# Four-layer model trunk: hybrid attention, SwiGLU, state-space scan, expert mixture, final norm

A Trainium2 kernel in Tile, and a series of changes to it. Each change is traced through the code, then its result is given.

The kernel keeps 256 tokens of `x` in SBUF and runs four layers over them in turn: hybrid attention, a dense SwiGLU, a state-space layer and a mixture of eight experts, then a final norm. Weights arrive through `load` into `raw` tiles of the pools that `ring` walks; in most layers `split` then makes a high and a low F32R half, and `mm3` adds three products of such halves. TensorE accumulates in eight PSUM banks, four of tag `pa` and two each of `pb` and `pc`, which ScalarE and VectorE empty. Python generators interleave the steps of a layer, and the expert layer gathers tokens into fixed-capacity places, runs each expert in four chunks and adds the results back with `scatter`. Tile derives every semaphore and slot reuse from the tile accesses in code order; a `tc.If` block treats tokens beyond the capacity.

## The inputs

The reference program's inputs, by name, type and shape:

~~~text
x: float32 [1, 256, 1024]
c: float32 [1, 1024]
hyb_norm: float32 [1, 1024]
hyb_mod_w: float32 [1, 1024, 3072]
hyb_mod_b: float32 [1, 3072]
hyb_w_in: float32 [1, 1024, 2856]
gla_gk_up: float32 [1, 16, 256]
gla_gk_bias: float32 [1, 256]
gla_out_norm: float32 [1, 128]
nsa_cmp_pe: float32 [1, 2, 32, 64]
nsa_cmp_w1: float32 [1, 2, 2048, 256]
nsa_cmp_w2: float32 [1, 2, 256, 64]
hyb_w_out: float32 [1, 1024, 1024]
dense_norm: float32 [1, 1024]
dense_mod_w: float32 [1, 1024, 3072]
dense_mod_b: float32 [1, 3072]
dense_w_gu: float32 [1, 1024, 5632]
dense_w_down: float32 [1, 2816, 1024]
ssm_norm: float32 [1, 1024]
ssm_mod_w: float32 [1, 1024, 3072]
ssm_mod_b: float32 [1, 3072]
ssm_w_in: float32 [1, 1024, 5152]
ssm_conv_w: float32 [1, 4, 3072]
ssm_conv_b: float32 [1, 3072]
ssm_dt_bias: float32 [1, 32]
ssm_a_log: float32 [1, 32]
ssm_d: float32 [1, 32]
ssm_gate_norm: float32 [1, 2048]
ssm_w_out: float32 [1, 2048, 1024]
moe_norm: float32 [1, 1024]
moe_mod_w: float32 [1, 1024, 3072]
moe_mod_b: float32 [1, 3072]
moe_router: float32 [1, 1024, 8]
moe_w_gu: float32 [1, 8, 1024, 7168]
moe_w_down: float32 [1, 8, 3584, 1024]
final_norm: float32 [1024]
~~~

## The kernel

This version passes the check below. Parts that the changes do not touch are left out, as marked.

~~~python
from contextlib import ExitStack
import numpy as np
import concourse.bass as bass
import concourse.tile as tile
from concourse import mybir
from concourse._compat import with_exitstack
F32 = mybir.dt.float32
BF16 = mybir.dt.bfloat16
F32R = mybir.dt.float32r
I32 = mybir.dt.int32
AF = mybir.ActivationFunctionType
OP = mybir.AluOpType
AX = mybir.AxisListType
D, T, KD = 1024, 256, 8
EPS = 1e-6
NEG = -1e30
FD = 2816
FE = 3584
NE = 8
CHUNKS = (1024, 1024, 1024, 512)
NS = 32
NGS = (3, 2, 3, 2, 3, 2, 3, 2)
NG = max(NGS)
CAP = NG * NS
PLACE_RANK = (0, 4, 1, 5, 2, 6, 3, 7)
MODS = ("hyb", "dense", "ssm", "moe")
# ... lines 27 to 32 left out
_PC_ALL = _PC["gkb"][0]
# ... lines 34 to 40 left out
_CS_EARLY = _CS["gmask"][0]
SSM_ORDER = "m p c p c c c c p c c p c c c c p c c c p p c p c c c p c p c c c c c p c p c p c c p c c p c c c c c c c c t c c c c c c c c c c c"
HYB_ORDER = "c s c k s s S k m u u k 0 g b V S g 1 V b m S u g m V F F S m m F g g m g V m g g g F o g o m g V g o g g g S o"
def _consts():
    i = np.arange(128)
    c = np.zeros((128, _cs_w), np.float32)
    def put(n, a):
        s, w = _CS[n]
        a = np.asarray(a, np.float32)
        c[:a.shape[0], s:s + w] = a.reshape(a.shape[0], w)
# ... lines 51 to 54 left out
    put("iota", np.tile(i, (128, 1)))
    e = np.arange(8)
    put("eprev", np.tile((e[None, :] < e[:, None]).reshape(1, 64), (128, 1)))
    put("prank", np.tile(PLACE_RANK, (128, 1)))
    put("pcap", np.tile(np.array(NGS) * NS, (128, 1)))
# ... lines 60 to 86 left out
def _layout(v):
# ... lines 88 to 90 left out
    def cols(a):
        return a.reshape(-1, 128).T
    def ktile(w, n):
        return w.reshape(w.shape[0] // 128, 128, -1, n).transpose(2, 1, 0, 3)
    def chans(w):
        return ktile(w, 128).reshape(-1, 2, 128, 8, 128).transpose(0, 2, 1, 3, 4)
    pc = np.zeros((128, _pc_w), np.float32)
    def put(n, a):
        s, w = _PC[n]
        pc[:a.shape[0], s:s + w] = a.reshape(a.shape[0], w)
# ... lines 101 to 120 left out
    put("gon", np.tile(f["gla_out_norm"][0], (128, 1)))
# ... lines 122 to 153 left out
def trunk_kernel(ctx: ExitStack, tc: tile.TileContext, d: dict, out: bass.AP):
    nc = tc.nc
    V, S, G, PE = nc.vector, nc.scalar, nc.gpsimd, nc.tensor
    PSUM = bass.MemoryType.PSUM
    act = S.activation
    cst = ctx.enter_context(tc.tile_pool(name="cst", bufs=1))
    raw_p = ctx.enter_context(tc.tile_pool(name="raw", bufs=6))
    sm = ctx.enter_context(tc.tile_pool(name="sm", bufs=2))
    ps_p = ctx.enter_context(tc.tile_pool(name="ps", bufs=2, space=PSUM))
    def pbank(tag):
        return ps_p.tile([128, 512], F32, name=tag, bufs=4 if tag == "pa" else 2)
    x = cst.tile([128, 2, D], F32, name="x")
    cs = cst.tile([128, _CS_EARLY], F32, name="cs")
    pc = cst.tile([128, _PC_ALL], F32, name="pc")
    scb = cst.tile([128, D], F32, name="scb")
# ... lines 169 to 173 left out
    def P(n):
        s, w = _PC[n]
        return pc[:, s:s + w]
    def K(n):
        s, w = _CS[n]
        return cs[:, s:s + w]
    ident = K("ident")
    raws, hls = [(raw_p, 6)], []
    turn = {"raw": 0, "hl": 0}
    def ring(which):
        pools = raws if which == "raw" else hls
        i = turn[which] % sum(n for _, n in pools)
        turn[which] += 1
        for p, n in pools:
            if i < n:
                return p
            i -= n
    def load(ap):
        ap = ap.rearrange("p a b c -> p (a b c)") if len(ap.shape) == 4 else ap.rearrange("p a b -> p (a b)")
        r = ring("raw").tile([128, 2048], F32, name="raw")
        nc.sync.dma_start(r[:, :ap.shape[1]], ap)
        return r[:, :ap.shape[1]]
    hi_last, lo_last = [None], [None]
    def split(r, after=()):
        n = r.shape[1]
        p = ring("hl")
        hi = p.tile([128, 1024], F32R, name="wh")
        lo = p.tile([128, 1024], F32R, name="wl")
# ... lines 202 to 207 left out
    def halves(ap, after=()):
        r = load(ap)
        n = r.shape[1] // 2
        for j in range(2):
            yield split(r[:, j * n:(j + 1) * n], after)
    def by_k(w, n):
        return [t.rearrange("p (k n) -> p k n", k=n) for t in w]
    def mm3(ps, a, b, start, stop, **kw):
        PE.matmul(ps, a[0], b[0], start=start, stop=False, **kw)
        PE.matmul(ps, a[0], b[1], start=False, stop=False, **kw)
        return PE.matmul(ps, a[1], b[0], start=False, stop=stop, **kw)
    scT = cst.tile([128, 8], F32, name="scT")
    macc = {m: cst.tile([128, 24], F32, name="mac_" + m) for m in MODS}
    junk_p = ctx.enter_context(tc.tile_pool(name="junk", bufs=1))
    def mod_load(m, j0, j1):
        for j in range(j0, j1):
            r = load(d[m + "_mod"][j])
            for q in range(2):
                jk = junk_p.tile([128, D], BF16, name="junk")
                V.scalar_tensor_tensor(jk, r[:, q * D:(q + 1) * D], 1.0, scb, op0=OP.mult, op1=OP.mult,
                                       accum_out=macc[m][:, 2 * j + q:2 * j + q + 1])
    def mod_cols(m, ks=(0, KD)):
        k0, k1 = 2 * ks[0], 2 * ks[1]
        sh, sc = macc[m][:, k0:k1:2], macc[m][:, k0 + 1:k1:2]
        V.tensor_add(macc[m][:, k0:k1], macc[m][:, k0:k1], P(m + "_b")[:, k0:k1])
        V.scalar_tensor_tensor(sc, sc, 1.0, P(m + "_nw")[:, ks[0]:ks[1]], op0=OP.add, op1=OP.mult)
        return sc, sh
    def mod_gate(m, g=None):
        g = cst.tile([128, D], F32, name="gate") if g is None else g
# ... lines 237 to 270 left out
    def rsqrt_(v, shape, pool=None, names=("rsy", "rst")):
        y = (pool or sm).tile(shape, F32, name=names[0])
        t = (pool or sm).tile(shape, F32, name=names[1])
        act(t, v, AF.Ln)
        act(y, t, AF.Exp, scale=-0.5)
        V.tensor_mul(t, y, y)
        V.scalar_tensor_tensor(t, t, -0.5, v, op0=OP.mult, op1=OP.mult)
        V.scalar_tensor_tensor(y, t, 1.5, y, op0=OP.add, op1=OP.mult)
        return y
    def exp_ln_after(ins):
        with tc.issue_after(ins.ins):
            S.preload_act_table_set("natural_log_exp_and_others")
    xss = [cst.tile([128, 1], F32, name=f"xss{i}") for i in range(4)]
    def x_square(b, hf):
        jk = junk_p.tile([128, D], BF16, name="junk")
        return act(jk[:, :512], x[:, b, hf * 512:(hf + 1) * 512], AF.Square, scale=D ** -0.5,
                   accum_out=xss[2 * b + hf])
    def x_rstd(b):
        v, t, y = (sm.tile([128, 1], F32, name=n) for n in ("xv", "rst", "rsy"))
        V.scalar_tensor_tensor(v, xss[2 * b], EPS, xss[2 * b + 1], op0=OP.add, op1=OP.add)
        act(t, v, AF.Ln)
        ex_last[0] = act(y, t, AF.Exp, scale=-0.5)
        V.scalar_tensor_tensor(t, y, v, y, op0=OP.mult, op1=OP.mult)
        rs_last[0] = V.scalar_tensor_tensor(y, t, -3.0, y, op0=OP.add, op1=OP.mult)
        return y
    ax = ctx.enter_context(ExitStack())
    hls.append((ax.enter_context(tc.tile_pool(name="hl", bufs=4)), 4))
    act_p = ax.enter_context(tc.tile_pool(name="act", bufs=1))
    def hpair():
        return (act_p.tile([128, KD, T], F32R, name="hh"), act_p.tile([128, KD, T], F32R, name="hl"))
    def split_act(hi, lo, ps, A=None, B=None, on_act=False):
# ... lines 302 to 306 left out
        f = sm.tile(list(ps.shape), F32, name="hf")
# ... lines 308 to 312 left out
    def x_diag(b, y):
        dg = sm.tile([128, 128], F32, name="dg")
        ins = V.tensor_scalar(dg, ident, y, -0.5, op0=OP.mult, op1=OP.mult)
        return dg, ins
# ... lines 317 to 325 left out
    def norm_h(m, dg):
        A, B = mod_cols(m)
        h = hpair()
        norm_T(dg, lambda k, ps: split_act(h[0][:, k], h[1][:, k], ps, A[:, k:k + 1], B[:, k:k + 1], k % 2))
        return h
    def proj_ch(h, w, ps, m=128):
        w3 = by_k(w, KD)
        for k in range(KD):
            mm3(ps, [t[:, k] for t in w3], [h[0][:, k], h[1][:, k]], k == 0, k == KD - 1)
    def proj_pair(h, ap):
        ps = pbank("pb")
        for j, w in enumerate(halves(ap)):
            proj_ch(h, w, ps[:, j * T:(j + 1) * T])
        return ps
    proj_last = [None]
    def proj_first(h, aps, after):
# ... lines 342 to 346 left out
        return pss
    def out_proj(act1, w, pa, first, last, banks=range(4)):
        for i in banks:
            b, hf = divmod(i, 2)
            mm3(pa[i], [t[:, b * 128:(b + 1) * 128] for t in act1],
                [t[:, hf * 512:hf * 512 + 512] for t in w], first, last)
    def out_last(acts, ws, pa, gate, diag=True, then=None):
        dg = []
        rs.clear()
        for i in range(4):
            b, hf = divmod(i, 2)
            for j, (a, w) in enumerate(zip(acts, ws)):
                out_proj(a, w, pa, False, j == len(acts) - 1, (i,))
            if then and i:
                then(*divmod(i - 1, 2))
            t = sm.tile([128, 512], F32, name="res", bufs=1)
            s = slice(hf * 512, hf * 512 + 512)
            V.tensor_mul(t, pa[i], gate[:, s])
            V.tensor_add(x[:, b, s], x[:, b, s], t)
            x_square(b, hf)
            if hf:
                y = x_rstd(b)
                t, ins = x_diag(b, y) if diag else (None, rs_last[0])
                dg.append((y, t))
                rs.append(rs_last[0])
        if then:
            then(1, 1)
        return dg, [(ins,)] * 4
    def resets(pool, p, n, c, name="resets"):
        t = pool.tile([p, n], BF16, name=name)
        G.memset(t, 1.0)
        G.memset(t.rearrange("p (a b) -> p a b", b=c)[:, :, 0:1], 0.0)
        return t
    def neg_softplus(pool, xt, shape, names=("sp_e", "sp_l", "sp_t")):
        e = pool.tile(shape, F32, name=names[0])
        l = pool.tile(shape, F32, name=names[1])
# ... lines 383 to 385 left out
        t = pool.tile(shape, F32, name=names[2])
# ... lines 387 to 400 left out
    with ExitStack() as hx:
        hp = hx.enter_context(tc.tile_pool(name="hyb", bufs=1))
        hw = hx.enter_context(tc.tile_pool(name="hybw", bufs=2))
        hc = hp.tile([128, _cs_w - _CS_EARLY], F32, name="hc")
        ph = hp.tile([128, _pc_w - _PC_ALL], F32, name="ph")
        def PH(n):
            s, w = _PC[n]
            return ph[:, s - _PC_ALL:s - _PC_ALL + w]
        def KH(n):
            s, w = _CS[n]
            return hc[:, s - _CS_EARLY:s - _CS_EARLY + w]
        xnT = [hp.tile([128, 4, T], F32, name=n) for n in ("mbh", "mbl")]
        def keep(k, ps):
            if k % 2:
                S.copy(xnT[k // 4][:, k % 4], ps)
            else:
                V.tensor_copy(xnT[k // 4][:, k % 4], ps)
# ... lines 418 to 420 left out
        for k in range(KD):
            mod_load("hyb", k, k + 1)
            A, B = mod_cols("hyb", (k, k + 1))
# ... lines 424 to 433 left out
        cmpT = hp.tile([128, 2, T], F32, name="cmpT")
        kT = hp.tile([128, 2, T], F32, name="kT")
        qbT = hp.tile([128, 4, T], F32, name="qbT")
        qa = hp.tile([128, 2, T], F32, name="qa")
        ka = hp.tile([128, 2, T], F32, name="ka")
# ... lines 439 to 444 left out
        vtok = hp.tile([128, 2, 256], F32, name="vtok")
        sig = hp.tile([128, 2, 24], F32, name="sig")
        lrT = hp.tile([16, T], F32, name="lrT")
        va = hp.tile([128, 2, 512], F32, name="va")
        ra = hp.tile([128, 2, 512], F32, name="ra")
        def chan(c):
            ps = pbank("pa")
            for j, w in enumerate(halves(d["w_ch"][c])):
                proj_ch(h, w, ps[:, j * T:(j + 1) * T])
            t, sc = dsts[c]
            act(f2(t), ps, AF.Copy, scale=sc)
# ... lines 456 to 483 left out
        kcT = hp.tile([128, 15], F32, name="kcT")
        vcb = hp.tile([128, 4, 128], F32, name="vcb")
        dup = KH("dup").rearrange("p (g m) -> p g m", g=2)
        cw2 = PH("cw2").rearrange("p (a t n) -> p a t n", a=2, t=2)
        blk = hp.tile([128, 16, 2, 16], F32, name="blk")
        G.memset(blk, 0.0)
        def compress(a):
            w1 = [load(d["cw1"][a, e]).rearrange("p (j n) -> p j n", j=8) for e in range(2)]
            pd = pbank("pc")
            for g in range(2):
                PE.matmul(pd[:, g * T:(g + 1) * T], dup[:, g], cmpT[:, a], start=True, stop=True)
                sh = hw.tile([128, T], F32, name="sh")
# ... lines 496 to 508 left out
            part = hw.tile([128, 256], F32, name="sh")
# ... lines 510 to 514 left out
            xs = hw.tile([128, 64], F32, name="gx")
            u = hw.tile([128, 64], F32, name="gu")
# ... lines 517 to 532 left out
            else:
                vc = hw.tile([128, 128], F32, name="vc", bufs=1)
# ... lines 535 to 543 left out
        cpT = hp.tile([128, T], F32, name="cpT")
        def cmp_branch():
# ... lines 546 to 551 left out
            cp = hp.tile([128, 16, 16], F32, name="cp")
# ... lines 553 to 557 left out
            cm = hp.tile([128, 16], F32, name="cm")
# ... lines 559 to 575 left out
        def scores(r):
            pr = [[hw.tile([128, 2, 128 * (q + 1)], F32, name=f"pr{q}{g}") for g in range(2)] for q in range(2)]
            nm = hw.tile([128, 2, 2, 2], F32, name="nm")
            sd = hw.tile([128, 2, 2, 2], F32, name="sd")
# ... lines 580 to 599 left out
        def values(pr, po):
            for a in range(2):
                tT = []
                for g in range(2):
# ... lines 604 to 607 left out
                    tT.append(hw.tile([128, 384], F32, name="tT"))
# ... lines 609 to 615 left out
        def all_scores():
            for r in range(4):
                prs.append(scores(r))
                yield
        def all_values():
            for r in range(4):
                pos_.append(pbank("pa"))
                values(prs[r], pos_[r])
                yield
        def finish():
            for r in range(4):
                PE.matmul(pos_[r][:, :T], vcb[:, r], cpT, start=False, stop=True, skip_group_check=True)
                split_act(mb[0][:, r], mb[1][:, r], pos_[r][:, :T])
                yield
# ... lines 630 to 638 left out
        def gla():
# ... lines 640 to 644 left out
            gx = hw.tile([128, 512], F32, name="glx", bufs=1)
# ... lines 646 to 650 left out
            cum = hp.tile([128, 8, 64], F32, name="sp_t")
            V.tensor_tensor_scan(f2(cum), resets(hp, 128, 512, 64), gx, 0.0, op0=OP.mult, op1=OP.add)
            eb = hp.tile([128, 2, T], F32, name="eb")
            ex = hp.tile([128, 512], F32, name="sp_e")
            act(f2(eb), f2(cum), AF.Exp, scale=1.0 / 16)
            act(ex, f2(cum), AF.Exp, scale=-1.0 / 16)
            en = hp.tile([128, 8, 64], F32, name="sp_l")
# ... lines 658 to 669 left out
            kt = hp.tile([128, 2, 2, 128], F32, name="kt")
            S.copy(kt.rearrange("p b t n -> p (b t n)"), pkt)
            yield
            st = [None] + [hp.tile([128, 2, 128], F32, name=f"st{n}") for n in range(1, 4)]
# ... lines 674 to 690 left out
            gss = hp.tile([128, 8], F32, name="gss")
            og = ra.rearrange("p b (h v) -> p b h v", h=4)
            for b in range(2):
                bs = slice(b * 128, (b + 1) * 128)
                at = hw.tile([128, 2, 2, 128], F32, name="at", bufs=1)
# ... lines 696 to 702 left out
                for p in range(2):
# ... lines 704 to 707 left out
                    for t in range(2):
# ... lines 709 to 715 left out
                        jk = junk_p.tile([128, D], BF16, name="junk")
# ... lines 717 to 732 left out
        gate = cst.tile([128, D], F32, name="gate")
        def mods():
# ... lines 735 to 739 left out
            for c in range(4):
                if c in (0, 3):
                    mod_load("dense", 2 * c, 2 * c + 2)
                else:
                    mod_sum(*mod_part("dense", c, hw.tile([128, 512], F32, name="at", bufs=1)))
                yield
        def consts():
            nc.sync.dma_start(hc, d["cs"][:, _CS_EARLY:])
            yield
            nc.sync.dma_start(ph, d["pc"][:, _PC_ALL:])
        mb = [hp.tile([128, 4, T], F32R, name=n) for n in ("mbh", "mbl")]
        steps = dict(c=consts(), s=toks(d["w_sm"], sm_done, 16), k=compress(0), u=compress(1), b=cmp_branch(), S=all_scores(),
                     V=all_values(), F=finish(), g=gla(), m=mods(), o=out_nsa())
        for st_ in HYB_ORDER.split():
            if st_.isdigit():
                chan(int(st_))
            else:
                next(steps[st_], None)
        for gen in steps.values():
            for _ in gen:
                pass
        ws = [w for i in range(2) for w in halves(d["w_out"][i])]
        dgs, after = out_last([(ma[0][:, k], ma[1][:, k]) for k in range(4)], ws, pa, gate)
        dgs = [g[1] for g in dgs]
    raws.append((ctx.enter_context(tc.tile_pool(name="raw2", bufs=3, side="right")), 3))
    late = ctx.enter_context(tc.tile_pool(name="late", bufs=1, side="right"))
    px = ctx.enter_context(ExitStack())
    part_p = px.enter_context(tc.tile_pool(name="part", bufs=2))
    parts = [mod_part("dense", c, part_p.tile([128, 512], F32, name="part")) for c in (4, 5)]
    h = norm_h("dense", dgs)
    with ExitStack() as dx:
        dp = dx.enter_context(tc.tile_pool(name="dns", bufs=3))
        last = [None]
        def swiglu(g, u):
            sg = dp.tile([128, T], F32, name="sg")
            last[0] = act(sg, g, AF.Silu)
            a = dp.tile([128, T], F32, name="a")
            V.tensor_mul(a, sg, u)
            ah = dp.tile([128, T], F32R, name="ah", bufs=6)
            al = dp.tile([128, T], F32R, name="al", bufs=6)
            S.copy(ah, a)
            V.tensor_sub(al, a, ah.bitcast(F32))
            return ah, al
        def gate_up(f):
            ps = proj_pair(h, d["d_gu"][f])
            return swiglu(ps[:, :T], ps[:, T:])
        pss = proj_first(h, [d["d_gu"][0], d["d_gu"][1]], after)
        gate = cst.tile([128, D], F32, name="gate")
# ... lines 788 to 791 left out
        acts += [gate_up(2), gate_up(3)]
        pa = [pbank("pa") for _ in range(4)]
        for j in range(9):
            for q, w in enumerate(halves(d["d_dn"][j])):
                out_proj(acts[2 * j + q], w, pa, j == 0 and q == 0, False)
            for f in (2 * j + 4, 2 * j + 5):
                if f < 22:
                    acts.append(gate_up(f))
            if j < 8:
                mod_load(*(("ssm", 3 * j, 3 * j + 3) if j < 4 else ("moe", 2 * j - 8, 2 * j - 6)))
        fw = scb
        nc.sync.dma_start(fw, bass.AP(tensor=d["fnorm"].tensor, offset=d["fnorm"].offset, ap=[[0, 128], [1, D]]))
        exp_ln_after(last[0])
        ws = [w for j in (9, 10) for w in halves(d["d_dn"][j])]
        dgs, after = out_last(acts[18:], ws, pa, gate)
        dgs = [g[1] for g in dgs]
    parts = [mod_part("moe", c, part_p.tile([128, 512], F32, name="part")) for c in (4, 5)]
    h = norm_h("ssm", dgs)
    with ExitStack() as sx:
        sy = sx.enter_context(tc.tile_pool(name="ssmy", bufs=3))
        sp = sx.enter_context(tc.tile_pool(name="ssm", bufs=1))
        sw = sx.enter_context(tc.tile_pool(name="ssmw", bufs=2))
        pdt = pbank("pb")
        proj_ch(h, split(load(d["s_dt"])), pdt[:32, :T], 32)
        dx_ = sw.tile([32, T], F32, name="sq")
        act(dx_, pdt[:32, :T], AF.Identity, bias=P("dtb")[:32])
        l = neg_softplus(sw, dx_, [32, T], ("fo", "fo", "seg"))
        dtv = sw.tile([32, T], F32, name="sq")
        V.scalar_tensor_tensor(dtv, dx_, 0.0, l, op0=OP.max, op1=OP.add)
        ea = sp.tile([32, 1], F32, name="ea")
        act(ea, P("alog")[:32], AF.Exp)
        V.tensor_scalar(dx_, dtv, ea, -1.0, op0=OP.mult, op1=OP.mult)
        cum = sw.tile([32, T], F32, name="fo")
        V.tensor_tensor_scan(cum, resets(sw, 32, T, 128, "seg"), dx_, 0.0, op0=OP.mult, op1=OP.add)
        dr = sx.enter_context(tc.tile_pool(name="dr", bufs=1, space=bass.MemoryType.DRAM)).tile([32, T], F32, name="dr")
        S.dma_start(dr, cum)
        dtd = sw.tile([32, 128], F32, name="ms", bufs=1)
        act(dtd, cum[:, :128], AF.Exp, bias=cum[:, 127:128], scale=-1.0)
        V.tensor_mul(dtd, dtd, dtv[:, :128])
        pk = pbank("pc")
        for i, s in enumerate((dtv[:, :128], dtv[:, 128:], cum[:, :128], cum[:, 128:], dtd)):
            PE.transpose(pk[:, 32 * i:32 * i + 32], s, ident[:32, :32])
        tk = sp.tile([128, 5, 32], F32, name="tk")
        S.copy(tk.rearrange("p a h -> p (a h)"), pk[:, :160])
        cw = P("cw").rearrange("p (c k) -> p c k", k=4)
        def conv(acc, ps, c):
            act(acc, ps, AF.Identity, bias=P("cb")[:, c:c + 1], scale=cw[:, c, 3:4])
            for i in (1, 2, 3):
                V.scalar_tensor_tensor(acc[:, i:], ps[:, :T - i], cw[:, c, 3 - i:4 - i], acc[:, i:],
                                       op0=OP.mult, op1=OP.add)
        xz = {}
        def s_proj(g):
            xbc = sw.tile([128, 6, T], F32, name="xbc")
            zs = sw.tile([128, 4, T], F32, name="zs", bufs=1)
            xz[g] = xbc, zs
            cs_ = (16 + g, 20 + g, 4 * g, 4 * g + 1, 4 * g + 2, 4 * g + 3)
            for i in range(3):
                if g == 0 and i < 2:
                    if i == 0:
                        pss = proj_first(h, [d["s_in"][0], d["s_in"][1]], after)
                    pq = [pss[2 * i][:, :T], pss[2 * i + 1][:, :T]]
                else:
                    ps = pbank("pa")
                    for j, w in enumerate(halves(d["s_in"][5 * g + i])):
                        proj_ch(h, w, ps[:, j * T:(j + 1) * T])
# ... lines 857 to 861 left out
            for i in range(2):
                ps = pbank("pa")
                pz.append(ps)
                for j, w in enumerate(halves(d["s_in"][5 * g + 3 + i])):
                    proj_ch(h, w, ps[:, j * T:(j + 1) * T])
# ... lines 867 to 873 left out
        def s_core(g):
            xbc, zs = xz[g]
            bT, cT, xT = xbc[:, 0], xbc[:, 1], xbc[:, 2:]
            pcb = pbank("pc")
            PE.matmul(pcb[:, :T], bT[:, :128], cT, start=True, stop=True)
            PE.matmul(pcb[:, T:T + 128], bT[:, 128:], cT[:, 128:], start=True, stop=True)
            cbm = sw.tile([128, 3, 128], F32, name="cbm", bufs=1)
            V.tensor_mul(cbm[:, 0], pcb[:, :128], tri)
            V.tensor_mul(cbm[:, 1], pcb[:, T:T + 128], tri)
            S.copy(cbm[:, 2], pcb[:, 128:T])
            xd = sw.tile([128, 3, 512], F32, name="xd", bufs=1)
            def x_tok(c):
                px = pbank("pc")
                for j in range(4):
                    PE.transpose(px[:, j * 128:(j + 1) * 128], xT[:, j, c * 128:(c + 1) * 128], ident)
                for o_, i in ((c, c),) + (((2, 4),) if c == 0 else ()):
                    V.tensor_mul(xd[:, o_].rearrange("p (h n) -> p h n", h=8),
                                 px.rearrange("p (h n) -> p h n", h=8),
                                 tk[:, i, 8 * g:8 * g + 8, None].to_broadcast([128, 8, 64]))
            cb = load(dr[8 * g:8 * g + 8].rearrange("h n -> (h n)")[None, :].to_broadcast([128, 8 * T])[:, None, :])
            def cums(j):
                return cb[:, 2 * j * T:2 * (j + 1) * T]
            y = xT
            pcu = cums(0)
            x_tok(0)
            x_tok(1)
            yield
            for j in range(4):
                h0 = 8 * g + 2 * j
                sg = sw.tile([128, 2, 2, 128], F32, name="seg")
                for e in range(2):
                    for c in range(2):
                        act(sg[:, e, c], pcu[:, e * T + c * 128:e * T + (c + 1) * 128], AF.Relu,
                            bias=tk[:, 2 + c, h0 + e:h0 + e + 1], scale=-1.0)
                fo = sw.tile([128, 2, 128], F32, name="fo")
                act(fo, pcu.rearrange("p (e n) -> p e n", e=2)[:, :, 128:], AF.Exp)
                act(sg, sg, AF.Exp, scale=-1.0)
                if j < 3:
                    pcu = cums(j + 1)
                V.tensor_mul(sg.rearrange("p e c n -> p e (c n)"), sg.rearrange("p e c n -> p e (c n)"),
                             cbm[:, 0:2].rearrange("p c n -> p (c n)")[:, None, :].to_broadcast([128, 2, 256]))
                V.tensor_mul(fo, fo, cbm[:, 2:3].to_broadcast([128, 2, 128]))
                yield
                py = pbank("pc")
                for e in range(2):
                    o_, cc = slice(64 * e, 64 * e + 64), slice(128 * j + 64 * e, 128 * j + 64 * e + 64)
                    PE.matmul(py[o_, :128], xd[:, 0, cc], sg[:, e, 0], start=True, stop=True)
                    PE.matmul(py[o_, 128:T], xd[:, 1, cc], sg[:, e, 1], start=True, stop=False)
                    PE.matmul(py[o_, 128:T], xd[:, 2, cc], fo[:, e], start=False, stop=True)
                V.scalar_tensor_tensor(y[:, j], xT[:, j], P("dsk")[:, 4 * g + j:4 * g + j + 1], py[:, :T],
                                       op0=OP.mult, op1=OP.add)
                V.tensor_mul(y[:, j], y[:, j], zs[:, j])
                yield
            yt = sy.tile([128, 4, T], F32, name="y") if g < 3 else sw.tile([128, 4, T], F32, name="zs", bufs=1)
            act(yt, y, AF.Square)
            pms = pbank("pc")
            for j in range(4):
                PE.matmul(pms[32 * j:32 * j + 32, :T], K("ones")[:, :32], yt[:, j], start=True, stop=True)
            ms = sw.tile([128, T], F32, name="ms", bufs=1)
            S.copy(ms, pms[:, :T])
            yield
            pms = pbank("pc")
            PE.matmul(pms[:, :T], K("sel32")[:, :1].to_broadcast([128, 128]), ms, start=True, stop=True)
            V.tensor_scalar(ms, pms[:, :T], 1.0 / 512, EPS, op0=OP.mult, op1=OP.add)
            ry = rsqrt_(ms, [128, T], sw, ("sq", "sq"))
# ... lines 939 to 949 left out
        def y_split(g):
            p, n, b = ((sy, "yl", 2), (sy, "yl", 2), (sw, "xbc", 2), (sy, "y", 3))[g]
            yl.append(p.tile([128, 4, T], F32R, name=n, bufs=b))
            S.copy(yh[g], ys[g])
            V.tensor_sub(yl[g], ys[g], yh[g].bitcast(F32))
# ... lines 955 to 964 left out
        gate = cst.tile([128, D], F32, name="gate")
        def mods():
            for p in parts:
                mod_sum(*p)
            yield
            mod_gate("ssm", gate)
        br = cst.tile([128, 8], F32, name="br")
        ra = cst.tile([128, KD, 8], F32, name="ra")
        A, B = mod_cols("moe")
        def router():
            V.tensor_scalar(fw, fw, -0.5, None, op0=OP.mult)
            V.tensor_scalar(A, A, -0.5, None, op0=OP.mult)
            r3 = P("router").rearrange("p (k e) -> p k e", k=KD)
            V.tensor_mul(ra, r3, A[:, :, None].to_broadcast([128, KD, 8]))
            rb = sw.tile([128, KD, 8], F32, name="ms", bufs=1)
            V.tensor_mul(rb, r3, B[:, :, None].to_broadcast([128, KD, 8]))
            V.tensor_reduce(br, rb.rearrange("p k e -> p e k"), axis=AX.X, op=OP.add)
            pbr = pbank("pc")
            PE.matmul(pbr[:, :8], K("ones"), br, start=True, stop=True)
            S.copy(br, pbr[:, :8])
            yield
        steps = dict(p=(t for g in range(1, 4) for t in s_proj(g)), c=(t for g in range(4) for t in s_core(g)),
# ... lines 987 to 993 left out
        ws = [w for j in (6, 7) for w in halves(d["s_out"][j])]
        pl = [pbank("pc") for _ in range(2)]
        xT = act_p.tile([128, 2, KD, 128], F32, name="hh")
        copied = [None]
        def logits(b, hf):
            ps = pbank("pb")
            ks = range(4 * hf, 4 * hf + 4)
            for q, k in enumerate(ks):
                PE.transpose(ps[:, q * 128:(q + 1) * 128], x[:, b, k * 128:(k + 1) * 128], ident)
            copied[0] = (V.tensor_copy if b and hf else S.copy)(
                xT[:, b, 4 * hf:4 * hf + 4].rearrange("p k n -> p (k n)"), ps)
            for k in ks:
                PE.matmul(pl[b][:, :128].rearrange("p (a e) -> p a e", e=8), xT[:, b, k],
                          ra[:, k, None, :].to_broadcast([128, 16, 8]), start=k == 0, stop=k == KD - 1)
        dgs, _ = out_last([(yh[3][:, i], yl[3][:, i]) for i in range(4)], ws, pa, gate, False, logits)
    px.close()
    ax.close()
    raws.append((ctx.enter_context(tc.tile_pool(name="raw3", bufs=7, side="right")), 7))
    with ExitStack() as mx:
        mp = mx.enter_context(tc.tile_pool(name="moe", bufs=1))
        mw = mx.enter_context(tc.tile_pool(name="moew", bufs=2))
        L, rk, mk, mr, po_ = (late.tile([128, 2, 8], F32, name=n) for n in ("L", "rk", "mk", "mr", "po_"))
        c1, c2 = (late.tile([128, 8, 8], F32, name=n) for n in ("c1", "c2"))
        iota = K("iota")
        pg0 = [pbank("pb") for _ in range(2)]
        s0 = mp.tile([128, 2, CAP], F32, name="s0")
        rx = mp.tile([128, 2], F32, name="rx")
        pp = pbank("pa")
        pw = pbank("pa")
        def run_on(after):
            with tc.issue_after(after.ins):
                return PE.matmul(pw, ident, cs[:, :512], start=True, stop=True)
        for b in range(2):
            V.scalar_tensor_tensor(L[:, b], pl[b][:, :8], dgs[b][0], br, op0=OP.mult, op1=OP.add)
            Li = L[:, b, :, None].to_broadcast([128, 8, 8])
            Lj = L[:, b, None, :].to_broadcast([128, 8, 8])
            V.tensor_tensor(c1, Lj, Li, op=OP.is_gt)
            V.tensor_tensor(c2, Lj, Li, op=OP.is_ge)
# ... lines 1032 to 1035 left out
            if b == 0:
                w0 = PE.matmul(pp[:, 8:16], K("ones"), mk[:, 0], start=True, stop=False)
            run_on(w0)
            V.tensor_scalar(mr[:, b], rk[:, b], 1.5, dgs[b][0], op0=OP.is_lt, op1=OP.mult)
# ... lines 1040 to 1046 left out
        gx = mp.tile([128, 4, KD, CAP], F32, name="gx")
        gs = mp.tile([128, NE, 2], F32, name="gs")
        mkp, pop, gep = (mp.tile([128, 2, 8], F32, name=n) for n in ("mkp", "pop", "gep"))
        ge = mp.tile([128, 2, 8], F32, name="ge")
# ... lines 1051 to 1057 left out
        xc = mp.tile([128, 2, D], F32, name="xc")
        def slots(places):
            m_, p_ = (mk, po_) if places == (0,) else (mkp, pop)
            sl = mw.tile([128, 2, 5 * NS], F32, name="sl", bufs=1)
# ... lines 1062 to 1067 left out
        def gather(places):
            sl, off = slots(places)
            W = off[-1]
            sr = mw.tile([128, 2, 5 * NS], F32, name="sr", bufs=1)
            for b in range(2):
                V.tensor_scalar(sr[:, b, :W], sl[:, b, :W], rx[:, b:b + 1], None, op0=OP.mult)
            for k in range(KD):
                if k % 2 == 0:
                    yield
                pgx = pbank("pc")
                for b in range(2):
                    PE.matmul(pgx[:, :W], xc[:, b, k * 128:(k + 1) * 128], sr[:, b, :W], start=b == 0, stop=b == 1)
                for i, e in enumerate(places):
                    src, dst = pgx[:, off[i]:off[i + 1]], gx[:, e % 4, k, :NGS[e] * NS]
                    if (k + i) % 2:
                        act(dst, src, AF.Identity, bias=B[:, k:k + 1], scale=A[:, k:k + 1])
                    else:
                        V.tensor_scalar(dst, src, A[:, k:k + 1], B[:, k:k + 1], op0=OP.mult, op1=OP.add)
            yield
            back(places, sl, off)
        def back(places, sl, off):
            quads = [(i, e, q) for i, e in enumerate(places) for q in range(-(-NGS[e] // 2))]
            stT = mw.tile([128, len(quads), 2, 2, 128], F32R, name="stT", padded_shape=[128, 3, 2, 2, 128])
# ... lines 1091 to 1112 left out
        def strips(ps, parts, start, stop):
            for j, (lhs, rhs) in enumerate(parts):
                up_last[0] = PE.matmul(ps[32 * j:32 * j + 32, :rhs.shape[1]], lhs, rhs, start=start, stop=stop)
        expert = [0] * NE
        def weights(e, w, *at):
            if e == 0:
                return w[(0,) + at]
            return w[(bass.ds(expert[e], 1),) + at].rearrange("a p k n -> p a k n")
# ... lines 1121 to 1133 left out
        def turn_a(e, a, w):
            at = mw.tile([128, 2 * NG, 128], F32, name="at", bufs=1)
            m = w // 128
            todo = [(r, q) for r in range(NGS[e]) for q in range(m)]
            for i in range(0, len(todo), 4):
                pt_ = pbank("pc")
                n = len(todo[i:i + 4])
                for j, (r, q) in enumerate(todo[i:i + 4]):
                    PE.transpose(pt_[:, j * 128:(j + 1) * 128], a[:, r, q * 128:(q + 1) * 128], ident)
                (V.tensor_copy if i else S.copy)(at[:, i:i + n].rearrange("p a n -> p (a n)"), pt_[:, :n * 128])
            return at
        def down(e, c, at, py):
            m = CHUNKS[c] // 512
            n = NGS[e]
            def part(blk, f, r, h):
                j, f_ = divmod(f, m)
                o_ = f % 2 * D + h * 512
                return at[:, r * m + f_, 32 * j:32 * j + 32], blk[:, o_:o_ + 512]
            for i in range(2 * m):
                blk = load(weights(e, d["e_dn"], 4 * c + i))
                for f in (2 * i, 2 * i + 1):
                    strips(py[0], [part(blk, f, r, h) for r in range(2) for h in range(2)],
                           c == 0 and f == 0, c == 3 and f == 4 * m - 1)
                if n == 3:
                    strips(py[1], [part(blk, f, 2, h) for f in (2 * i, 2 * i + 1) for h in range(2)],
                           c == 0 and i == 0, c == 3 and i == 2 * m - 1)
        def scaled(e, py):
            yh, yl = (mw.tile([128, 2, 512], F32R, name=n, bufs=1) for n in ("yh", "yl"))
            for q, p in enumerate(py):
                V.scalar_tensor_tensor(y_, p, gs[:, e, q:q + 1], gate2, op0=OP.mult, op1=OP.mult)
                S.copy(yh[:, q], y_)
                V.tensor_sub(yl[:, q], y_, yh[:, q].bitcast(F32))
            return yh, yl
        def scatter(e, y, h):
            n = -(-NGS[e] // 2)
            ds = slice(h * 512, h * 512 + 512)
            pso = [pbank("pc") for _ in range(2)]
            for b in range(2):
                for i, (q, p) in enumerate((q, p) for q in range(n) for p in y):
                    PE.matmul(pso[b], at_place[e, q][:, h, b], p[:, q], start=i == 0, stop=i == 2 * n - 1)
                V.tensor_add(x[:, b, ds], x[:, b, ds], pso[b])
# ... lines 1175 to 1177 left out
        f0 = mp.tile([128, 2, 8], F32, name="f0")
        f1 = mp.tile([128, 2, 8], F32, name="f1")
        V.tensor_scalar(f0, rk, 0.0, None, op0=OP.is_equal)
        V.tensor_scalar(f1, rk, 1.0, None, op0=OP.is_equal)
        v0 = mp.tile([128, 4, 2], F32, name="v0")
        tm = mp.tile([128, 2, 8], F32, name="tm")
# ... lines 1184 to 1196 left out
        nt = mp.tile([128, 8], F32, name="nt")
        V.tensor_copy(nt, pn[:, :8])
        exc = mp.tile([128, 8], F32, name="exc")
# ... lines 1200 to 1211 left out
        ids = mp.tile([128, 8], I32, name="ids")
        V.tensor_copy(ids, nt)
        for t_, tp in ((po_, pop), (mk, mkp), (ge, gep)):
            for b in range(2):
                V.tensor_mul(c1, c2, t_[:, b, None, :].to_broadcast([128, 8, 8]))
                V.tensor_reduce(tp[:, b], c1, axis=AX.X, op=OP.add)
        capx = mp.tile([128, 8], F32, name="capx")
        V.tensor_mul(c1, c2, K("pcap")[:, :, None].to_broadcast([128, 8, 8]))
        V.tensor_reduce(capx, c1.rearrange("p i j -> p j i"), axis=AX.X, op=OP.add)
        V.tensor_sub(exc, exc, capx)
        mxc = mp.tile([128, 1], F32, name="mxc")
        V.tensor_reduce(mxc, exc, axis=AX.X, op=OP.max)
        V.tensor_scalar(mxc, mxc, 0.0, None, op0=OP.max)
        mxi = mp.tile([128, 1], I32, name="mxi")
        V.tensor_copy(mxi, mxc)
        both = cst.tile([128, D], F32, name="gate")
        gate2, y_ = both[:, :512], both[:, 512:]
        def moe_gate():
            V.tensor_add(macc["moe"][:, 16:], macc["moe"][:, 16:], P("moe_b")[:, 16:])
            ps = pbank("pc")
            for q in range(4):
                for j in range(4):
                    k = 16 + 4 * (j % 2) + q
                    PE.matmul(ps[32 * j:32 * j + 32, q * 128:(q + 1) * 128],
                              macc["moe"][:, k:k + 1].to_broadcast([128, 32]), ident, start=True, stop=True)
            S.copy(gate2, ps)
        prev = y = None
        for e in range(NE):
            nxt = gather(tuple(range(e + 1, min(e + 3, NE)))) if e % 2 == 0 else iter(())
            if e:
                expert[e] = nc.values_load(ids[0:1, e:e + 1], engines=[mybir.EngineType.SP], min_val=0, max_val=NE - 1)
            for c in range(len(CHUNKS)):
                w = CHUNKS[c] // 4
                up = gate_up(e, c)
                pg = next(up)
                if prev:
                    at = turn_a(prev[0], prev[2], CHUNKS[prev[1]] // 4)
                if y is not None:
                    next(up)
                    scatter(y[0], y[1], 1)
                    y = None
                for i, _ in enumerate(up):
                    if i == 2 and (e, c) != (0, 0):
                        next(nxt, None)
                sg = mw.tile([128, NG, 256], F32, name="sg", bufs=1)
                for r in range(NGS[e]):
                    last = act(sg[:, r, :w], pg[r][:, :w], AF.Silu)
                    V.tensor_mul(sg[:, r, :w], sg[:, r, :w], pg[r][:, w:2 * w])
                if (e, c) == (0, 0):
                    with tc.issue_after(up_last[0].ins):
                        moe_gate()
                        for b in range(2):
                            S.copy(xc[:, b], x[:, b])
                        back((0,), *slots((0,)))
                else:
                    next(nxt, None)
                if prev:
                    pe_, pc_, _, py_ = prev
                    down(pe_, pc_, at, py_)
                    if pc_ == len(CHUNKS) - 1:
                        y = pe_, scaled(pe_, py_)
                        scatter(pe_, y[1], 0)
                if c == 0:
                    py = [pbank("pb") for _ in range(-(-NGS[e] // 2))]
                prev = e, c, sg, py
            for _ in nxt:
                pass
        exp_ln_after(last)
        down(NE - 1, len(CHUNKS) - 1, turn_a(NE - 1, sg, w), py)
        y = scaled(NE - 1, py)
        for h in range(2):
            scatter(NE - 1, y, h)
        def final():
            xf = ring("raw").tile([128, 2048], F32, name="raw").rearrange("p (b n) -> p b n", b=2)
            h0, h1 = slice(0, 512), slice(512, D)
            for b in range(2):
                G.tensor_mul(xf[:, b, h0], x[:, b, h0], fw[:, h0])
            x_square(0, 0)
            x_square(1, 0)
            x_square(0, 1)
            y = [x_rstd(0)]
            jk = mw.tile([128, 512], F32, name="sg", bufs=1)
            V.scalar_tensor_tensor(jk, x[:, 1, h1], 1.0 / D, x[:, 1, h1], op0=OP.mult, op1=OP.mult,
                                   accum_out=xss[3])
            y.append(x_rstd(1))
            for b in range(2):
                V.scalar_tensor_tensor(xf[:, b, h1], x[:, b, h1], y[b], fw[:, h1], op0=OP.mult, op1=OP.mult)
                with tc.issue_after(ex_last[0].ins):
                    act(xf[:, b, h0], xf[:, b, h0], AF.Copy, scale=y[b])
                for s in (h1, h0):
                    nc.sync.dma_start(out[0, b * 128:(b + 1) * 128, s], xf[:, b, s])
        final()
        nmax = nc.values_load(mxi[0:1, 0:1], min_val=0, max_val=T)
        with tc.If(nmax > 0):
            for b in range(2):
                V.tensor_sub(po_[:, b], po_[:, b], capx)
            gate = cst.tile([128, D], F32, name="gate")
            for h_ in range(2):
                ps = pbank("pc")
                for q in range(4):
                    k = 4 * h_ + q
                    PE.matmul(ps[:, q * 128:(q + 1) * 128], macc["moe"][:, 16 + k:17 + k].to_broadcast([128, 128]),
                              ident, start=True, stop=True)
                S.copy(gate[:, h_ * 512:(h_ + 1) * 512], ps)
            with tc.For_i(0, NE, 1) as e:
                for base in (0, 128):
                    s2 = mw.tile([128, 2, 128], F32, name="sl", bufs=1)
                    s2r = mw.tile([128, 2, 128], F32, name="sr", bufs=1)
                    s2t = mw.tile([128, 2, 128], F32, name="yh", bufs=1)
# ... lines 1321 to 1325 left out
                    for k in range(KD):
                        ks = slice(k * 128, (k + 1) * 128)
                        pgx = pbank("pc")
                        for b in range(2):
# ... lines 1330 to 1332 left out
                    for b in range(2):
                        PE.transpose(pst[:, b * 128:(b + 1) * 128], s2[:, b], ident)
                    S.copy(s2t.rearrange("p b n -> p (b n)"), pst[:, :256])
                    pgt = pbank("pc")
                    for b in range(2):
# ... lines 1338 to 1340 left out
                    for f0 in range(0, FE, 512):
# ... lines 1342 to 1354 left out
                        sg = mw.tile([128, 512], F32, name="sg", bufs=1)
# ... lines 1356 to 1363 left out
                        at = mw.tile([128, 512], F32, name="at", bufs=1)
# ... lines 1365 to 1372 left out
                    for n in range(2):
                        ns = slice(n * 512, (n + 1) * 512)
                        yo = mw.tile([128, 512], F32, name="yl", bufs=1)
# ... lines 1376 to 1384 left out
def kernel(**inputs):
# ... lines 1386 to 1389 left out
    aps = {k: nc.dram_tensor(f"in_{k}_dram", a.shape, mybir.dt.from_np(a.dtype), kind="ExternalInput").ap()
           for k, a in arrays.items()}
    out = nc.dram_tensor("out_0_dram", (1, T, D), F32, kind="ExternalOutput").ap()
# ... lines 1393 to 1397 left out
~~~

## The check

Each version is built for the chip and then run in the instruction-level simulator with its race detector on. The run must end, and the outputs must be finite and agree with the reference within bounds. A version can fail by a data race (a PSUM bank conflict among them), a semaphore race, a deadlock, NaN or inf, wrong values, a read of memory that it has not written, or a refusal by the build. The simulator fills memory that was never written with NaN and refuses most reads of bytes that still belong to an earlier tile. Tile gives a tile its slot at its first write; tiles of one tag take their slots in the order in which the code first writes them, while other ready work may be reordered; a deadlock over slots is found when the kernel is built.

## Change 1, to the kernel above

~~~diff
--- before.py
+++ after.py
@@ -1237,7 +1237,7 @@
             S.copy(gate2, ps)
         prev = y = None
         for e in range(NE):
-            nxt = gather(tuple(range(e + 1, min(e + 3, NE)))) if e % 2 == 0 else iter(())
+            nxt = gather((1,) if e == 0 else (e + 1, e + 2)) if e == 0 or e % 2 and e < NE - 1 else iter(())
             if e:
                 expert[e] = nc.values_load(ids[0:1, e:e + 1], engines=[mybir.EngineType.SP], min_val=0, max_val=NE - 1)
             for c in range(len(CHUNKS)):
@@ -1277,10 +1277,24 @@
             for _ in nxt:
                 pass
         exp_ln_after(last)
-        down(NE - 1, len(CHUNKS) - 1, turn_a(NE - 1, sg, w), py)
-        y = scaled(NE - 1, py)
-        for h in range(2):
-            scatter(NE - 1, y, h)
+        at = turn_a(NE - 1, sg, w)
+        pso = [[pbank("pa") for h in range(2)] for b in range(2)]
+        for b in range(2):
+            for h in range(2):
+                PE.matmul(pso[b][h], ident, x[:, b, h * 512:h * 512 + 512], start=True, stop=False)
+        down(NE - 1, len(CHUNKS) - 1, at, py)
+        yh, yl = (mw.tile([128, 2, 512], F32R, name=n, bufs=1) for n in ("yh", "yl"))
+        for q in range(2):
+            s = slice(q * 256, q * 256 + 256)
+            V.scalar_tensor_tensor(y_[:, s], py[0][:, s], gs[:, NE - 1, 0:1], gate2[:, s], op0=OP.mult, op1=OP.mult)
+            S.copy(yh[:, 0, s], y_[:, s])
+        for q in range(2):
+            s = slice(q * 256, q * 256 + 256)
+            V.tensor_sub(yl[:, 0, s], y_[:, s], yh[:, 0, s].bitcast(F32))
+        for b in range(2):
+            for h in range(2):
+                for p in (yh, yl):
+                    PE.matmul(pso[b][h], at_place[NE - 1, 0][:, h, b], p[:, 0], start=False, stop=p is yl)
         def final():
             xf = ring("raw").tile([128, 2048], F32, name="raw").rearrange("p (b n) -> p b n", b=2)
             h0, h1 = slice(0, 512), slice(512, D)
@@ -1300,7 +1314,19 @@
                     act(xf[:, b, h0], xf[:, b, h0], AF.Copy, scale=y[b])
                 for s in (h1, h0):
                     nc.sync.dma_start(out[0, b * 128:(b + 1) * 128, s], xf[:, b, s])
-        final()
+        xf = ring("raw").tile([128, 2048], F32, name="raw").rearrange("p (b n) -> p b n", b=2)
+        for b in range(2):
+            for h in range(2):
+                jk = junk_p.tile([128, D], BF16, name="junk")
+                act(jk[:, :512], pso[b][h], AF.Square, scale=D ** -0.5, accum_out=xss[2 * b + h])
+            y = x_rstd(b)
+            for h in range(2):
+                s = slice(h * 512, h * 512 + 512)
+                V.scalar_tensor_tensor(xf[:, b, s], pso[b][h], y, fw[:, s], op0=OP.mult, op1=OP.mult)
+                (nc.sync, S)[h].dma_start(out[0, b * 128:(b + 1) * 128, s], xf[:, b, s])
+        for b in range(2):
+            for h in range(2):
+                S.copy(x[:, b, h * 512:h * 512 + 512], pso[b][h])
         nmax = nc.values_load(mxi[0:1, 0:1], min_val=0, max_val=T)
         with tc.If(nmax > 0):
             for b in range(2):
~~~

The change regroups the `gather` calls into experts 1, (2, 3), (4, 5), (6, 7), and sums the last expert with an identity copy of `x` in four `pso` banks that feed the norm and output directly. Two things are to be checked: whether each `stT` slot outlives the last `scatter` reading it through `at_place`, and whether every `pso` bank holds the complete `x` plus the last expert's contribution.

Pool `mw` has `bufs=2`, so the `stT` tiles alternate between two slots: (0,), (1,), (2, 3), (4, 5), (6, 7), with 2, 1, 3, 3 and 3 quads, within the padded 3. A chunk advances `nxt` at most twice, and `gather` reaches `back` only on its sixth step, so no sooner than chunk 2. Expert e is last read by `scatter(y[0], y[1], 1)` in chunk 1 of trip e + 1. Tile (2, 3), made in trip 1, follows expert 0's last read; (4, 5), made in trip 3, follows expert 1's in trip 2; (6, 7), made in trip 5, follows expert 3's in trip 4. Every slot outlives its readers.

The `ident` matmuls write all 512 columns of four `pa` banks with `start=True`, after expert 6's last `scatter`. `turn_a` uses `pc` and `down` writes `pb`, so nothing clears those banks. `NGS[7]` is 2, hence one quad, and `p[:, 0]` of `yh` and `yl` is the whole contribution, added by `start=False`. The four `S.copy` lines refresh `x` and free the banks before `tc.If`.

Verdict: it passes the check.

Result: the version passed the check.

## Change 2, on top of change 1

~~~diff
--- before.py
+++ after.py
@@ -761,7 +761,7 @@
         ws = [w for i in range(2) for w in halves(d["w_out"][i])]
         dgs, after = out_last([(ma[0][:, k], ma[1][:, k]) for k in range(4)], ws, pa, gate)
         dgs = [g[1] for g in dgs]
-    raws.append((ctx.enter_context(tc.tile_pool(name="raw2", bufs=3, side="right")), 3))
+    raws.append((ctx.enter_context(tc.tile_pool(name="raw2", bufs=2, side="right")), 2))
     late = ctx.enter_context(tc.tile_pool(name="late", bufs=1, side="right"))
     px = ctx.enter_context(ExitStack())
     part_p = px.enter_context(tc.tile_pool(name="part", bufs=2))
@@ -825,6 +825,14 @@
         V.tensor_tensor_scan(cum, resets(sw, 32, T, 128, "seg"), dx_, 0.0, op0=OP.mult, op1=OP.add)
         dr = sx.enter_context(tc.tile_pool(name="dr", bufs=1, space=bass.MemoryType.DRAM)).tile([32, T], F32, name="dr")
         S.dma_start(dr, cum)
+        cbs = []
+        def cum_load():
+            i = len(cbs)
+            if i < 8:
+                cbs.append(sp.tile([128, 4 * T], F32, name="cb", bufs=2))
+                S.dma_start(cbs[i], dr[4 * i:4 * i + 4].rearrange("h n -> (h n)")[None, :].to_broadcast([128, 4 * T]))
+        cum_load()
+        cum_load()
         dtd = sw.tile([32, 128], F32, name="ms", bufs=1)
         act(dtd, cum[:, :128], AF.Exp, bias=cum[:, 127:128], scale=-1.0)
         V.tensor_mul(dtd, dtd, dtv[:, :128])
@@ -890,9 +898,8 @@
                     V.tensor_mul(xd[:, o_].rearrange("p (h n) -> p h n", h=8),
                                  px.rearrange("p (h n) -> p h n", h=8),
                                  tk[:, i, 8 * g:8 * g + 8, None].to_broadcast([128, 8, 64]))
-            cb = load(dr[8 * g:8 * g + 8].rearrange("h n -> (h n)")[None, :].to_broadcast([128, 8 * T])[:, None, :])
             def cums(j):
-                return cb[:, 2 * j * T:2 * (j + 1) * T]
+                return cbs[2 * g + j // 2][:, j % 2 * 2 * T:(j % 2 + 1) * 2 * T]
             y = xT
             pcu = cums(0)
             x_tok(0)
@@ -908,6 +915,8 @@
                 fo = sw.tile([128, 2, 128], F32, name="fo")
                 act(fo, pcu.rearrange("p (e n) -> p e n", e=2)[:, :, 128:], AF.Exp)
                 act(sg, sg, AF.Exp, scale=-1.0)
+                if j % 2:
+                    cum_load()
                 if j < 3:
                     pcu = cums(j + 1)
                 V.tensor_mul(sg.rearrange("p e c n -> p e (c n)"), sg.rearrange("p e c n -> p e (c n)"),
@@ -1008,7 +1017,7 @@
         dgs, _ = out_last([(yh[3][:, i], yl[3][:, i]) for i in range(4)], ws, pa, gate, False, logits)
     px.close()
     ax.close()
-    raws.append((ctx.enter_context(tc.tile_pool(name="raw3", bufs=7, side="right")), 7))
+    raws.append((ctx.enter_context(tc.tile_pool(name="raw3", bufs=8, side="right")), 8))
     with ExitStack() as mx:
         mp = mx.enter_context(tc.tile_pool(name="moe", bufs=1))
         mw = mx.enter_context(tc.tile_pool(name="moew", bufs=2))
@@ -1237,7 +1246,7 @@
             S.copy(gate2, ps)
         prev = y = None
         for e in range(NE):
-            nxt = gather((1,) if e == 0 else (e + 1, e + 2)) if e == 0 or e % 2 and e < NE - 1 else iter(())
+            nxt = gather(tuple(range(e + 1, min(e + 3, NE)))) if e % 2 == 0 else iter(())
             if e:
                 expert[e] = nc.values_load(ids[0:1, e:e + 1], engines=[mybir.EngineType.SP], min_val=0, max_val=NE - 1)
             for c in range(len(CHUNKS)):
~~~

The change loads the `dr` broadcast into two rotating `cb` tiles through `cum_load`, resizes `raw2` and `raw3` to two and eight buffers, and restores the earlier `gather` grouping. Two things are to be checked: whether each `cbs` entry holds the heads that `cums` asks for until their last read, and whether the `ring` order over the resized pools lets every load obtain a slot.

`cum_load` runs twice up front and then at j = 1 and j = 3 of each g, stopping at eight tiles; tile i holds heads 4i to 4i + 3. `cums(j)` reads tile 2g + j // 2 from column (j % 2) * 2T, which is head 8g + 2j, the code's `h0`. At j = 1 the new tile 2g + 2 takes the slot of tile 2g, whose last readers are the `act` lines on `pcu` above the call; at j = 3, tile 2g + 3 replaces 2g + 1 likewise. Each entry lasts until its final read.

`ring` now counts 6 + 2 = 8, later 16, which equals 6 + 3 + 7. `mod_load`, `halves` and `down` read each load before making another, and no `raw` tile is held across `s_core` any more, so these loads wait only on earlier readers. In bytes, two 4 KiB `cb` tiles replace one 8 KiB `raw2` buffer.

With groups (1, 2), (3, 4), (5, 6), (7,), `stT` slots are reused in trips 2, 4 and 6, after the old holders' last `scatter` in trips 1, 3 and 5.

Verdict: it passes the check.

Result: the version passed the check.

## Change 3, to the kernel above

~~~diff
--- before.py
+++ after.py
@@ -1003,12 +1003,11 @@
             copied[0] = (V.tensor_copy if b and hf else S.copy)(
                 xT[:, b, 4 * hf:4 * hf + 4].rearrange("p k n -> p (k n)"), ps)
             for k in ks:
-                PE.matmul(pl[b][:, :128].rearrange("p (a e) -> p a e", e=8), xT[:, b, k],
-                          ra[:, k, None, :].to_broadcast([128, 16, 8]), start=k == 0, stop=k == KD - 1)
+                PE.matmul(pl[b][:, 8 * k:8 * k + 8], xT[:, b, k], ra[:, k], start=True, stop=True)
         dgs, _ = out_last([(yh[3][:, i], yl[3][:, i]) for i in range(4)], ws, pa, gate, False, logits)
     px.close()
     ax.close()
-    raws.append((ctx.enter_context(tc.tile_pool(name="raw3", bufs=7, side="right")), 7))
+    raws.append((ctx.enter_context(tc.tile_pool(name="raw3", bufs=5, side="right")), 5))
     with ExitStack() as mx:
         mp = mx.enter_context(tc.tile_pool(name="moe", bufs=1))
         mw = mx.enter_context(tc.tile_pool(name="moew", bufs=2))
~~~

The change writes each router block's product to its own eight columns of `pl[b]` as a separate start-and-stop matmul, and gives `raw3` five buffers instead of seven. Two things are to be checked: whether the columns of `pl[b]` from which `L` is computed hold the logits summed over all `KD` blocks, and whether `ring` with the smaller `raw3` still gives every load a slot.

`logits` now sends block k to `pl[b][:, 8 * k:8 * k + 8]`, with `start=True, stop=True` on each of the eight matmuls. Columns 0 to 7 receive the product of `xT[:, b, 0]` and `ra[:, 0]` alone; blocks 1 to 7 go to columns 8 to 63. A later `start=True` in the same bank clears status bits and leaves data, as the Trainium skill's PSUM page says, so nothing is added into columns 0 to 7. The reader is unchanged: `V.scalar_tensor_tensor(L[:, b], pl[b][:, :8], dgs[b][0], br, op0=OP.mult, op1=OP.add)`. It takes eight columns, so `L` holds the dot product over 128 of the 1024 channels, scaled by `dgs[b][0]`, plus `br`.

With `raw3` at five, `ring` counts 6 + 3 + 5 = 14 tiles, and `down` reads each `blk` in the `strips` directly behind its load, so those loads wait only on earlier reads.

The first place decides. The comparisons of `Lj` with `Li` start from these partial logits, and `mr` keeps the experts whose `rk` is under 1.5. Tokens are sent to experts chosen from one block, and the output departs from the reference.

Verdict: it gives wrong values.

Result: the version gave wrong values.

~~~text
output 0 (1, 256, 1024): relative error 1.463e-01 (under 2e-2 is asked for); farthest at (0, 69, 66): 0.5491251349449158 for -1.213580846786499
~~~
